# A change to a kernel

A Trainium2 kernel in raw Bass. Each change is traced through the code before it is run; then its result is given, and at the end why.

## The inputs

From the reference program:

~~~python
D_MODEL = 1024
BATCH = 1
SEQ = 512
DEPTH = 1
GRID_W = 64
CTX_LEN = 256
GLA_HEADS = 4
GLA_DK = 64
GLA_DV = 128
GLA_WIDTH = GLA_HEADS * GLA_DV
GATE_RANK = 16
GATE_NORMALIZER = 16.0
CHUNK = 64
POOL_WINDOWS = (2, 4, 8, 16)
POOL_GROUP = 128
POOL_WIDTH = POOL_GROUP * len(POOL_WINDOWS)
MIX_WIDTH = GLA_WIDTH + POOL_WIDTH
Q_COLS = GLA_HEADS * GLA_DK
K_COLS = GLA_HEADS * GLA_DK
V_COLS = GLA_WIDTH
G_COLS = GLA_WIDTH
A_COLS = 2 * GATE_RANK
P_COLS = POOL_WIDTH
OFF_K = Q_COLS
OFF_V = OFF_K + K_COLS
OFF_G = OFF_V + V_COLS
OFF_A = OFF_G + G_COLS
OFF_P = OFF_A + A_COLS
IN_COLS = OFF_P + P_COLS
N_GROUPS = 4
EXPERTS_PER_GROUP = 8
N_EXPERTS = N_GROUPS * EXPERTS_PER_GROUP
TOP_K_INNER = 2
D_EXPERT = 256
EPS = 1e-6
DEPTH_2 = 2
N_A_LAYERS = DEPTH_2 // 2
N_B_LAYERS = DEPTH_2 - N_A_LAYERS
GDN_HEADS = 8
GDN_DK = 128
GDN_DV = 128
GDN_KDIM = GDN_HEADS * GDN_DK
GDN_VDIM = GDN_HEADS * GDN_DV
QKV_DIM = 2 * GDN_KDIM + GDN_VDIM
CONV_WIDTH = 4
SB_HEADS = 8
def setup_inputs(seed=0):
    out = dict(first_inputs(seed))
    for name, value in second_inputs(seed + 1).items():
        if name != "x":
            out[name + "_2"] = value
    return out
def setup_inputs(seed=0):
    import zlib
    import numpy as np
    out = dict(_drawn_inputs(seed))
    spreads = {}
    factors = {'attn_norm_2': 5.377,
     'ffn_norm_2': 5.193,
     'gdn_o_gain_2': 8.0,
     'kv_norm_2': 23.134,
     'k_gain_2': 22.888,
     'sb_q_gain_2': 26.708}
    for name, (base, spread) in spreads.items():
        noise = np.random.default_rng([zlib.crc32(name.encode()), seed]).standard_normal(out[name].shape)
        drawn = base * np.exp(spread * noise) if base else spread * noise
        out[name] = __import__('jax').numpy.asarray(drawn.astype(out[name].dtype))
    for name, factor in factors.items():
        out[name] = (out[name] * factor).astype(out[name].dtype)
    return out
~~~

## The kernel

This version passes the check below. Parts that the changes do not touch are left out, as marked.

~~~python
from contextlib import ExitStack
import numpy as np
import concourse.bass as bass
from concourse import mybir
F32 = mybir.dt.float32
U8 = mybir.dt.uint8
F32R = mybir.dt.float32r
ALU = mybir.AluOpType
ACT = mybir.ActivationFunctionType
AX = mybir.AxisListType
P = 128
D = 1024
# ... lines 13 to 22 left out
HEADS = 8
# ... lines 24 to 45 left out
TABLES = Cols([("ident", P), ("ones", P), ("fold", 2), ("hot", 15), ("incl", P), ("strict", P), ("after", P),
# ... lines 47 to 52 left out
def tables():
    t = np.zeros((P, TABLES.n), np.float32)
    j, i = np.arange(P)[:, None], np.arange(P)[None, :]
    t[:, TABLES["ident"]] = j == i
    t[:, TABLES["ones"]] = 1
# ... lines 58 to 101 left out
def program(nc, xT, ctxT, stream, experts, small, params, heads8, wdec, table, windows, outT):
    with ExitStack() as ctx:
# ... lines 104 to 129 left out
        ps = ctx.enter_context(nc.psum_tensor("ps", [P, 8, 512], F32))
# ... lines 131 to 133 left out
        ident = tab[:, TABLES["ident"]]
        ones = tab[:, TABLES["ones"]]
# ... lines 136 to 149 left out
                    src = stream[b]
                else:
                    sp.wait_ge(blocks_done, i * SLOTS + back)
                    src = flat(stream[bass.ds(i * SLOTS + b, 1)].rearrange("a p n -> p a n"))
                sp.dma_start(ring[:, s, :], src).then_inc(block_in[s], 16)
            while issued[0] < SLOTS and issued[0] < upto_block:
                one(issued[0])
                issued[0] += 1
            turns = (upto_block - issued[0]) // SLOTS
            if turns > 1:
                with sp.Fori(0, turns) as i:
                    for j in range(SLOTS):
                        one(issued[0] + j, i)
                issued[0] += turns * SLOTS
            while issued[0] < upto_block:
                one(issued[0])
                issued[0] += 1
        def block_here(pe, b, later=None):
            v = 16 * (b // SLOTS + 1)
            pe.wait_ge(block_in[b % SLOTS], v if later is None else later * 16 + v)
            return ring[:, b % SLOTS, :]
        def dense_tile(pe, w, act, out):
            for k in range(KT):
                m = pe.matmul(out, w[:, k * P:(k + 1) * P], act[:, k, :], start=k == 0, stop=k == KT - 1)
            m.then_inc(blocks_done, 1)
        def credit(pool, sems):
            for pair in sems:
                for s in pair:
# ... lines 178 to 183 stand in the diff
                r = slice(32 * (k % 4), 32 * (k % 4) + 32)
                for half in range(2):
                    m = pe.matmul(ps[r, bank + half, :], cs[:, k, :], w[:, half * 512:(half + 1) * 512],
                                  start=k < 4, stop=k >= 4)
                m.then_inc(blocks_done, 1)
        def mod_columns(pe, mrow, bank):
            for n in range(KT):
                m = pe.matmul(ps[:, bank, 2 * n:2 * n + 2], mrow[:, n * P:(n + 1) * P], tab[:, TABLES["fold"]],
                              start=True, stop=True)
            return m
        def norm(name, src, dst, gain, shift=None, n=T, also=None, loads=None):
            with ExitStack() as st:
                sq = sb(name + "_sq", [P, KT, n], on=st)
                rs = sb(name + "_rs", [P, n], on=st)
                squared, summed, root, scaled = (sem(name + s) for s in ("_squared", "_summed", "_root", "_scaled"))
                with nc.Block() as block:
                    if loads:
                        block.sync(loads)
                    @block.scalar
                    def _(act):
                        for k in range(KT):
                            act.activation(sq[:, k, :], src[:, k, :], ACT.Square).then_inc(squared, 1)
                        act.wait_ge(root, 1)
                        act.activation(rs[:, :], rs[:, :], ACT.Sqrt).then_inc(root, 1)
                        if shift is not None:
                            for k in range(KT):
                                act.wait_ge(scaled, k + 1)
                                act.activation(dst[:, k, :], dst[:, k, :], ACT.Identity, bias=shift(k))
                    @block.tensor
                    def _(pe):
                        for k in range(KT):
                            pe.wait_ge(squared, k + 1)
                            m = pe.matmul(ps[:, 0, 0:n], ones, sq[:, k, :], start=k == 0, stop=k == KT - 1)
# ... lines 217 to 284 left out
        with nc.Block() as block:
# ... lines 286 to 303 left out
                    pool.tensor_copy(w_hi[:, n % 2, :], ring[:, s, :]).then_inc(w_rounded, 1)
                    pool.wait_ge(w_rounded, n + 1)
                    pool.tensor_tensor(ring_lo[:, s, :], ring[:, s, :], w_hi[:, n % 2, :].bitcast(F32), ALU.subtract
                                       ).then_inc(w_split, 1)
            @block.tensor
            def _(pe):
                def decays(dp):
                    if dp:
                        pe.wait_ge(z_read, 2 * dp)
                        pe.wait_ge(z_abs, 2 * dp)
                    pe.matmul(ps[:, 4, :], wd[:, dp * P:(dp + 1) * P], aT[:, 0:T], start=True, stop=True)
                    pe.matmul(ps[:, 5, 0:CTX], wd[:, dp * P:(dp + 1) * P], aT[:, T:TA],
                              start=True, stop=True).then_inc(z_sum, 1)
                def split_here(n):
                    pe.wait_ge(w_split, n + 1)
                    return w_hi[:, n % 2, :], ring_lo[:, ORDER[n] % SLOTS, :]
                pe.wait_ge(cs_ready, 1)
                pe.wait_ge(first_in, 16)
                mod_rows(pe, 0, range(KT), 0)
                for k in range(KT):
                    pe.wait_ge(squared, k + 1)
                    pe.matmul(ps[:, 6, :], ones, sq_x[:, k, :], start=k == 0, stop=k == KT - 1)
                for k in range(KT):
                    pe.wait_ge(squared, KT + k + 1)
                    m = pe.matmul(ps[:, 7, 0:CTX], ones, sq_c[:, k, :], start=k == 0, stop=k == KT - 1)
                m.then_inc(summed, 1)
                mod_rows(pe, KT, range(KT), 2)
# ... lines 331 to 336 stand in the diff
                    pe.wait_ge(h_split, k + 1)
                    m = three(pe, ps[0:32, 6, :], wa_hi[:, k, :], wa_lo[:, k, :], h_hi[:, k, :], h_lo[:, k, :],
                              k == 0, k == KT - 1)
                m.then_inc(a_sum, 1)
                for n in range(2):
                    hi, lo = split_here(n)
                    for k in range(KT):
                        c = slice(k * P, (k + 1) * P)
                        m = three(pe, ps[:, n, :], hi[:, c], lo[:, c], h_hi[:, k, :], h_lo[:, k, :],
                                  k == 0, k == KT - 1)
                    m.then_inc(blocks_done, 1)
                for k in range(KT):
                    pe.wait_ge(c_split, k + 1)
                    m = three(pe, ps[0:32, 7, 0:CTX], wa_hi[:, k, :], wa_lo[:, k, :], c_hi[:, k, :], c_lo[:, k, :],
                              k == 0, k == KT - 1)
                m.then_inc(a_sum, 1)
                pe.wait_ge(mod_ready, 2)
                pe.wait_ge(kept_act, A_C)
                pe.wait_ge(wd_in, 32)
                decays(0)
                for n in range(2, 4):
                    hi, lo = split_here(n)
                    for k in range(KT):
                        c = slice(k * P, (k + 1) * P)
                        three(pe, ps[:, n, :], hi[:, c], lo[:, c], h_hi[:, k, :], h_lo[:, k, :], k == 0, k == KT - 1)
# ... lines 362 to 367 stand in the diff
                    hi, lo = split_here(4 + b)
                    for kk in range(2):
                        k, c = 2 * b + kk, slice(kk * 512, (kk + 1) * 512)
                        for t in range(6):
                            if t < TT:
                                a_hi, a_lo = (h[:, k, t * P:(t + 1) * P] for h in (h_hi, h_lo))
                            else:
                                a_hi, a_lo = (h[:, k, (t - TT) * P:(t - TT + 1) * P] for h in (c_hi, c_lo))
                            m = three(pe, ps[:, t if t < TT else t + 2, :], a_hi, a_lo, hi[:, c], lo[:, c],
                                      k == 0, k == KT - 1)
                    m.then_inc(blocks_done, 1)
                    if b == 1:
                        decays(2)
                decays(3)
                def half_rows(j):
                    if j % 2 == 0:
                        if j == 0:
                            pe.wait_ge(kept_act, V_ACT)
                            pe.wait_ge(kept_dve, V_DVE)
                        else:
                            pe.wait_ge(row_kept, 2 + j // 2)
                    mod_rows_at(pe, j)
                def mod_rows_at(pe, j):
                    first = AP_ + 5 * j + 1
                    for r in range(4):
                        k = 4 * (j % 2) + r
                        w = block_here(pe, first + r)
                        rows = slice(32 * r, 32 * r + 32)
                        for half in range(2):
                            m = pe.matmul(ps[rows, 6 + half, :], cs[:, k, :], w[:, half * 512:(half + 1) * 512],
                                          start=k < 4, stop=k >= 4)
                        m.then_inc(blocks_done, 1)
                def columns_of(t):
                    pe.wait_ge(row_kept, 3 + t)
                    if t == 0:
                        pe.wait_ge(z_read, 8)
                        pe.wait_ge(z_abs, 8)
                    if t >= 2:
# ... lines 406 to 411 stand in the diff
                        pe.wait_ge(kept_dve, V_DVE)
                    for k in range(KT):
                        c = slice(k * P, (k + 1) * P)
                        m = three(pe, ps[:, j, :], hi[:, c], lo[:, c], h_hi[:, k, :], h_lo[:, k, :],
                                  k == 0, k == KT - 1)
                    m.then_inc(blocks_done, 1)
                    if j == 3:
                        columns_of(0)
# ... lines 420 to 425 stand in the diff
                        for t in range(TT):
                            m = three(pe, ps[:, t, :], h_hi[:, k, t * P:(t + 1) * P], h_lo[:, k, t * P:(t + 1) * P],
                                      hi[:, c], lo[:, c], k == 0, k == KT - 1)
                    m.then_inc(blocks_done, 1)
                    if b == 1:
                        columns_of(1)
                    if b == 3:
                        columns_of(2)
                    half_rows(4 + b)
                columns_of(3)
            @block.scalar
            def _(act):
                act.dma_start(par[:, :], params).then_inc(par_in, 16)
                act.dma_start(tab[:, 0:FIRST], table[:, 0:FIRST]).then_inc(first_in, 16)
                act.dma_start(res[:, :, :], xT.rearrange("(k p) t -> p k t", p=P)).then_inc(x_in, 16)
                act.dma_start(hctx[:, :, :], ctxT.rearrange("(k p) t -> p k t", p=P)).then_inc(c_in, 16)
                act.dma_start(sml[:, :], small).then_inc(sml_in, 16)
                act.dma_start(ab8[:, :], heads8).then_inc(small_in, 16)
                act.wait_ge(par_in, 16)
                act.wait_ge(cs_zero, 1)
                act.activation(cs[:, :, 0:2], par[:, PARAMS["cvec"]].rearrange("p (k c) -> p k c", c=2),
                               ACT.Silu).then_inc(cs_ready, 1)
                act.wait_ge(x_in, 16)
                for k in range(KT):
                    act.activation(sq_x[:, k, :], res[:, k, :], ACT.Square).then_inc(squared, 1)
                act.wait_ge(c_in, 16)
                for k in range(KT):
                    act.activation(sq_c[:, k, :], hctx[:, k, :], ACT.Square).then_inc(squared, 1)
# ... lines 454 to 465 left out
                def keep(out, bank, scale=1.0, width=T, rows=slice(0, P)):
                    act.activation(out, ps[rows, bank, 0:width], ACT.Copy, scale=scale).then_inc(kept_act, 1)
# ... lines 468 to 530 left out
            def _(ve):
# ... lines 532 to 544 left out
                def modulation(t, bank):
                    ve.wait_ge(mod_turned, t + 1)
                    ve.tensor_tensor(mod[:, 8 * t:8 * t + 8, :], ps[:, bank, 0:16].rearrange("p (n c) -> p n c", c=2),
# ... lines 548 to 622 left out
        with nc.Block() as block:
            @block.tensor
            def _(pe):
                def turn(n):
# ... lines 627 to 629 left out
                    for dp in range(4):
                        m = pe.transpose(ps[:, 6 + n % 2, dp * P:(dp + 1) * P], kst[:, dp, t * P:(t + 1) * P], ident)
# ... lines 632 to 757 left out
        with nc.Block() as block:
# ... lines 759 to 765 left out
            def _(pe):
# ... lines 767 to 771 left out
                def window_sums(g):
# ... lines 773 to 775 left out
                    for t in range(TT):
# ... lines 777 to 782 left out
                        m = pe.transpose(own[:, out], ptok[:, t, g * P:(g + 1) * P], ident)
# ... lines 784 to 964 left out
        with nc.Block() as block:
# ... lines 966 to 982 left out
            def _(pe):
                def logits_of(n):
# ... lines 985 to 987 left out
                    for t in range(TT):
                        m = pe.transpose(ps[:, 2 + n % 2, t * P:(t + 1) * P], hn[:, n, t * P:(t + 1) * P], ident)
# ... lines 990 to 1012 left out
                for n, x in ((KT - 1, 0), (KT, KT - 1)):
                    pe.wait_ge(x_summed, n - 1 if n < KT else KT - 2)
                    pe.wait_ge(x_squared, n)
                    m = pe.matmul(ps[64:128, 4, :], ones[:, 0:64], x_sq[:, x, :], start=x == 0, stop=x == KT - 1)
# ... lines 1017 to 1020 left out
                for t in range(TT):
                    m = pe.transpose(ps[:, 7, t * P:(t + 1) * P], lg_rows[:, t * P:(t + 1) * P], ident)
# ... lines 1023 to 1027 left out
                for b in range(TT):
                    m = pe.matmul(ps[:, 5, (b + 1) * NEXP:(TT + 1) * NEXP], ones,
# ... lines 1030 to 1087 left out
            def _(ve):
# ... lines 1089 to 1174 left out
                step(ve.tensor_tensor_scan(upto_, ones[:, 0:NEXP], more, 0.0, ALU.mult, ALU.add))
# ... lines 1176 to 1228 left out
        with nc.Block() as block:
# ... lines 1230 to 1285 left out
            def _(pe):
                def turn_tokens(s):
                    for k in range(KT):
                        m = pe.transpose(ps[:, 2 + k // 4, (k % 4) * P:(k % 4 + 1) * P],
                                         hg[:, s, k * P:(k + 1) * P], ident)
                    m.then_inc(M["turned"][s], 1)
                def up(s, part):
                    for k in part:
# ... lines 1294 to 1298 left out
                def turn_hidden(i, s):
                    pe.wait_ge(M["hid_done"][s], i + 1)
                    for f in range(2):
                        m = pe.transpose(ps[:, s, f * P:(f + 1) * P], hid[:, s, f * P:(f + 1) * P], ident)
# ... lines 1303 to 1388 left out
        Q = sb("Q", [P, HEADS, T], on=gdn)
        K = sb("K", [P, HEADS, T], on=gdn)
        Z = sb("Z", [P, HEADS, T], on=gdn)
        gcols = sb("gcols", [P, 3, TT, HEADS], on=gdn)
        egl = sb("egl", [P, HEADS, TT], on=gdn)
# ... lines 1394 to 1419 left out
        def part(x, t, h):
# ... lines 1421 to 1425 left out
        with nc.Block() as block:
# ... lines 1427 to 1432 left out
            def turns(eng, one_turn, last):
                one_turn(0, None, False)
                with eng.Fori(0, HEADS // 2 - 2) as i:
                    one_turn(i + 1, i, False)
                one_turn(HEADS // 2 - 1, HEADS // 2 - 2, True)
                last(HEADS // 2 - 1)
# ... lines 1439 to 1443 left out
            def _(pe):
# ... lines 1445 to 1457 left out
                    pe.wait_ge(spread_set, 2)
                    if t >= 2:
                        pe.wait_ge(rooted_x, t - 1)
                    for k in range(KT):
                        pe.wait_ge(squared_x, 2 * t + k // 4 + 1)
                        m = pe.matmul(ps[:, 4 + t % 2, 0:P], spread[:, k, :], j_sq[:, t % 2, k, :],
                                      start=k == 0, stop=k == KT - 1)
                    m.then_inc(mean_sum, 1)
                def everywhere(t):
                    pe.wait_ge(inverted_x, t + 1)
                    if t >= 2:
                        pe.wait_ge(scaled_x, 8 * (t - 1))
                        pe.wait_ge(fin_kept, t - 1)
                    for n in range(2):
                        m = pe.matmul(ps[:, 6 + t % 2, n * P:(n + 1) * P],
                                      tab[:, n * P // 2:n * P // 2 + 1].to_broadcast([P, P]),
                                      x_root[:, t * P:(t + 1) * P], start=True, stop=True)
                    m.then_inc(inv_out, 1)
                merge(0)
                merge(1)
                mean(0)
                merge(2)
                everywhere(0)
                mean(1)
                merge(3)
                everywhere(1)
                mean(2)
# ... lines 1485 to 1490 stand in the diff
                pe.wait_ge(fin_kept, TT)
                for k in range(KT):
                    pe.wait_ge(h_split, k // 4 + 1)
                    m = three(pe, ps[0:40, 7, :], ab_hi[:, k, :], ab_lo[:, k, :], g_hi[:, k, :], g_lo[:, k, :],
                              k == 0, k == KT - 1)
                m.then_inc(ab_done, 1)
                def turned_gates():
                    pe.wait_ge(ab_dve, 6)
                    for a in range(3):
                        for t in range(TT):
                            o = (a * TT + t) * 8
                            m = pe.transpose(ps[:, 7, o:o + 8], rows[:, a, t * P:(t + 1) * P], tab[0:8, 0:8])
                    m.then_inc(ab_tr, 1)
                def sums(u, before):
                    for j in range(2):
                        pe.wait_ge(squared[u], before * 2 + j + 1)
                        if j == 0:
                            pe.wait_ge(conved[u], before * 3 + 3)
                        else:
                            pe.wait_ge(gated_z[u], before + 1)
                        pe.matmul(ps[:, 4 * u + 2 + j, :], ones, sq[:, u, j, :], start=True, stop=True
                                  ).then_inc(summed[u], 1)
                def one_turn(t, before, final):
                    def tile(u, j):
                        if before is not None:
                            if j < 2:
                                pe.wait_ge(conved[u], before * 3 + j + 1)
                            else:
                                pe.wait_ge(mean_read[u], before * 2 + j - 1)
                        n = place_of(u, j)
                        if before is None and n == 7:
                            pe.wait_ge(ab_cols, 1)
                        pe.wait_ge(w_split, t * 8 + n + 1)
                        for k in range(KT):
                            c = slice(k * P, (k + 1) * P)
                            m = three(pe, ps[:, 4 * u + j, :], g_w[:, n % 4, c], ring_lo[:, (BG + n) % SLOTS, c],
                                      g_hi[:, k, :], g_lo[:, k, :], k == 0, k == KT - 1)
                        m.then_inc(blocks_done, 1)
                    for u in range(2):
                        tile(u, 0)
                        tile(u, 1)
                        if before is not None:
                            sums(u, before)
                    if before is None:
                        turned_gates()
                    for u in range(2):
# ... lines 1537 to 1542 stand in the diff
                    pool.wait_ge(w_rounded, t * 8 + n + 1)
                    s = (BG + n) % SLOTS
                    pool.tensor_tensor(ring_lo[:, s, :], ring[:, s, :], g_w[:, n % 4, :].bitcast(F32), ALU.subtract
                                       ).then_inc(w_split, 1)
                for n in range(4):
                    rest_of_block(0, n)
                for t in range(TT - 1):
                    for h in range(2):
                        pool.wait_ge(h_rounded, 2 * t + h + 1)
                        pool.tensor_tensor(part(g_lo, t, h), part(hn, t, h), part(g_hi, t, h).bitcast(F32), ALU.subtract
                                           ).then_inc(early_split, 1)
                for n in range(4, 8):
                    rest_of_block(0, n)
                with pool.Fori(0, HEADS // 2 - 1) as i:
                    for n in range(8):
                        rest_of_block(i + 1, n)
            @block.scalar
            def _(act):
                def round_block(t, n):
                    s = (BG + n) % SLOTS
                    act.wait_ge(block_in[s], t * 16 + 16 * ((BG + n) // SLOTS + 1))
                    act.activation(g_w[:, n % 4, :], ring[:, s, :], ACT.Copy).then_inc(w_rounded, 1)
                wab = sml[:, SMALL["wab"]].rearrange("p (k n) -> p k n", k=KT)
                act.activation(ab_hi[:, :, 0:8], wab[:, :, 8:16], ACT.Copy).then_inc(ab_rounded, 1)
                act.activation(ab_hi[:, :, 32:40], wab[:, :, 0:8], ACT.Copy).then_inc(ab_rounded, 1)
                for x in (ab_hi, ab_lo):
                    act.activation(x[:, :, 8:32], tab[:, 0:KT * 24].rearrange("p (k n) -> p k n", k=KT), ACT.Copy,
                                   scale=0.0).then_inc(ab_rounded, 1)
# ... lines 1571 to 1573 left out
                def square_x(t):
                    if t >= 2:
                        act.wait_ge(mean_sum, t - 1)
                    for h in range(2):
                        act.wait_ge(x_ready, 8 * t + 4 * h + 4)
                        act.activation(j_sq[:, t % 2, 4 * h:4 * h + 4, :], part(res, t, h), ACT.Square
# ... lines 1580 to 1584 left out
                def round_x(t):
# ... lines 1586 to 1588 left out
                    for h in range(2):
                        act.activation(part(g_hi, t, h), part(hn, t, h), ACT.Copy).then_inc(h_rounded, 1)
# ... lines 1591 to 1651 left out
            def _(ve):
# ... lines 1653 to 1658 left out
                def set_weigh(t):
                    if t >= 2:
                        ve.wait_ge(merged, 2 * (t - 1))
                    for a in range(2):
                        ve.tensor_scalar(weigh[:, t % 2, a, :], ident, wts[:, a, t, :], None, ALU.mult
# ... lines 1664 to 1709 left out
                for h in range(2):
                    ve.wait_ge(h_rounded, 2 * TT - 1 + h)
                    ve.tensor_tensor(part(g_lo, TT - 1, h), part(hn, TT - 1, h), part(g_hi, TT - 1, h).bitcast(F32),
# ... lines 1713 to 1769 left out
        KD = sb("KD", [P, HEADS, T], on=gdn)
# ... lines 1771 to 1781 left out
        S = {n: [sem(f"i_{n}{u}") for u in range(2)] for n in names}
        zeroed = sem("i_zeroed")
        NPAIR = HEADS // 2
# ... lines 1785 to 1791 left out
        with nc.Block() as block:
            @block.tensor
            def _(pe):
# ... lines 1795 to 1807 left out
                def spread_rows(p, u):
                    h = 2 * p + u
                    if p:
                        pe.wait_ge(S["kd_ready"][u], p)
                        pe.wait_ge(S["kv_ready"][u], 2 * TT * p)
                    for a in range(2):
                        m = pe.matmul(ps[:, 4 * u + a, :], tab[0:8, h:h + 1].to_broadcast([8, P]), rows[:, a, :],
                                      start=True, stop=True)
                    m.then_inc(S["spread"][u], 1)
                def pair_products(p, u):
                    h = 2 * p + u
                    pe.wait_ge(S["diff"][u], 2 * p + 1)
                    pe.wait_ge(S["exprow"][u], p + 1)
                    pe.wait_ge(S["beta"][u], p + 1)
                    four(ps[:, 4 * u, :], K[:, h, :], K[:, h, :])
                    four(ps[:, 4 * u + 1, :], K[:, h, :], Q[:, h, :]).then_inc(S["paired"][u], 1)
                def turn_t(p, u):
                    pe.wait_ge(S["dve"][u], DVES * p + 7)
                    for n in range(TT):
                        near = slice(n * H, n * H + H)
                        for b in range(2):
                            m = pe.matmul(ps[H * b:H * b + H, 4 * u, near], tT2[:, p % 2, u, near],
                                          ident[:, H * b:H * b + H], start=True, stop=True)
                    m.then_inc(S["t_tr"][u], 1)
                def turn_kv(p, u):
                    h = 2 * p + u
                    pe.wait_ge(S["t_copy"][u], p + 1)
                    for n in range(TT):
                        c = slice(n * P, (n + 1) * P)
                        pe.transpose(ps[:, 4 * u, c], K[:, h, c], ident)
                        m = pe.transpose(ps[:, 4 * u + 1, c], V[:, h, c], ident)
# ... lines 1839 to 1844 left out
                        if lv == 1:
                            pe.wait_ge(S["t_copy"][u], p + 1)
                            if p:
                                pe.wait_ge(S["fin_kept"][u], 2 * p)
                        else:
                            pe.wait_ge(S["tn_up"][u], NUPS * p + lv - 1)
                        blocks(ps[:, 4 * u + 3, TT * H:], bmT[:, u, :], tn, True, False, (1,) if last else (0, 1)
                               ).then_inc(S["m_done"][u], 1)
                    for u in range(2):
                        tT = tT2[:, p % 2, u, :]
                        pe.wait_ge(S["m_copy"][u], COPIES * p + (COPIES if last else 2 * lv))
                        if not last:
                            if lv > 1:
                                pe.wait_ge(S["tT_up"][u], TUPS * p + lv - 1)
                            blocks(ps[:, 4 * u + 3, 0:TT * H], tT, mm_[:, u, :], False, True)
                            m = blocks(ps[:, 4 * u + 2, 0:TT * H], mm_[:, u, :], tT, True, False)
                        else:
                            pe.wait_ge(S["tT_up"][u], TUPS * p + LEVELS)
                            for n in range(TT):
                                off = slice(n * P + H, n * P + P)
                                m = pe.matmul(ps[0:H, 4 * u + 2, n * H:n * H + H], mm_[:, u, off], whole[:, u, off],
                                              start=True, stop=True)
                        m.then_inc(S["xy_done"][u], 1)
                def finish(p, u):
                    h = 2 * p + u
                    pe.wait_ge(S["tT_up"][u], TUPS * (p + 1))
                    pe.wait_ge(S["kv_ready"][u], 2 * TT * (p + 1))
# ... lines 1872 to 1878 stand in the diff
                    beside = {1: spread_rows, 3: pair_products, 4: turn_t, 5: turn_kv} if p + 1 < NPAIR else {}
                    for lv in range(1, LEVELS + 1):
                        level(p, lv)
                        if lv in beside:
                            for u in both:
                                beside[lv](p + 1, u)
                    for u in both:
                        finish(p, u)
            @block.scalar
            def _(act):
                def exps(p, u):
                    act.wait_ge(S["spread"][u], p + 1)
                    if p:
                        act.wait_ge(S["qdec"][u], p)
                        act.wait_ge(S["dve"][u], DVES * p)
                    act.wait_ge(S["diff"][u], 2 * p + 1)
                    act.activation(er[:, u, :], ps[:, 4 * u, :], ACT.Exp).then_inc(S["exprow"][u], 1)
                    act.wait_ge(S["diff"][u], 2 * p + 2)
                    act.activation(dm[:, u, :], dm[:, u, :], ACT.Exp).then_inc(S["expd"][u], 1)
                def keep_t(p, u):
                    act.wait_ge(S["t_tr"][u], p + 1)
                    act.activation(tn2[:, p % 2, u, :], ps[:, 4 * u, 0:TT * H], ACT.Copy).then_inc(S["t_copy"][u], 1)
                def keep_kv(p, u):
                    h = 2 * p + u
                    act.wait_ge(S["kv_tr"][u], p + 1)
                    for a, bank, keep in ((1, 4 * u + 1, V), (2, 4 * u, K)):
                        if keep is K:
                            act.wait_ge(S["kd_ready"][u], p + 1)
                        for n in range(TT):
                            c = slice(n * P, (n + 1) * P)
                            act.activation(keep[:, h, c], ps[:, bank, c], ACT.Copy, scale=gcols[:, a, n, h:h + 1]
# ... lines 1910 to 1922 left out
                for part in (exps, keep_t, keep_kv):
                    for u in range(2):
                        part(0, u)
# ... lines 1926 to 1964 left out
            def _(ve):
# ... lines 1966 to 1987 left out
                def first_level(p, u):
# ... lines 1989 to 1999 left out
                    for b in range(2):
                        r = slice(H * b, H * b + H)
                        ve.tensor_tensor(side(t, b), ident[r, r].unsqueeze(1).to_broadcast([H, TT, H]), side(t, b),
# ... lines 2003 to 2026 left out
                for part in (difference, decays, read_products, first_level, keep_kd):
                    for u in range(2):
                        part(0, u)
# ... lines 2030 to 2054 left out
        St = sb("St", [P, HEADS, P], on=st)
        vn = sb("vn", [P, HEADS, P], on=st)
# ... lines 2057 to 2075 left out
            return slice(n * P, (n + 1) * P)
        def four_heads(x):
            return x.rearrange("p (h e) -> p h e", h=4)
        with nc.Block() as block:
            @block.sync
            def _(sp):
                load_blocks(sp, STREAM["gu0"].start + SLOTS)
            @block.tensor
            def _(pe):
                def norm_sums(n):
                    rows = slice(32 * n, 32 * n + 8)
                    for h in range(HEADS):
                        pe.wait_ge(o_squared[h // 4], n + 1)
                        m = pe.matmul(ps[rows, 4, 0:P], tab[:, hot - h:hot - h + 8], sqb[:, h, :],
                                      start=h == 0, stop=h == HEADS - 1)
                    m.then_inc(n_sum, 1)
                def norm_back(n):
                    rows = slice(32 * n, 32 * n + 8)
                    pe.wait_ge(n_inv, n + 1)
                    for g in range(2):
                        if n:
                            pe.wait_ge(z_scaled[g], n)
                        for h in range(4):
                            c = 32 * n + 4 * g + h
                            m = pe.matmul(ps[:, 6 + g, h * P:(h + 1) * P], tab[rows, c:c + 1].to_broadcast([8, P]),
                                          nrm[rows, :], start=True, stop=True)
                        m.then_inc(n_back[g], 1)
# ... lines 2103 to 2108 stand in the diff
                                          start=True, stop=True)
                        m.then_inc(ws_done[g], 1)
                    if n:
                        norm_sums(n - 1)
                    for g in range(2):
                        pe.wait_ge(vn_done[g], n + 1)
                        if n:
                            pe.wait_ge(o_squared[g], n)
                            pe.wait_ge(o_kept2[g], n)
                        for h in range(4):
                            out = ps[:, 2 + g, h * P:(h + 1) * P]
                            pe.matmul(out, St[:, 4 * g + h, :], Q[:, 4 * g + h, c], start=True, stop=False)
                            m = pe.matmul(out, vn[:, 4 * g + h, :], AT[:, 4 * g + h, c], start=False, stop=True)
                        m.then_inc(so_done[g], 1)
                        if n < TT - 1:
                            if n and g == 0:
                                pe.wait_ge(n_root, n)
                            for h in range(4):
                                m = pe.matmul(ps[:, 4 + g, h * P:(h + 1) * P], KD[:, 4 * g + h, c],
                                              vn[:, 4 * g + h, :], start=True, stop=True)
                            m.then_inc(sd_done[g], 1)
# ... lines 2130 to 2136 stand in the diff
                        c = slice(k * P, (k + 1) * P)
                        if n == 0:
                            pe.wait_ge(x_split[k // 4], TT)
                        m = three(pe, ps[:, n, :], w_hi[:, n % 2, c], w_lo[:, n % 2, c],
                                  a_hi[:, k, :], a_lo[:, k, :], k == 0, k == KT - 1)
                    m.then_inc(used, 1)
            @block.vector
            def _(ve):
                def new_values(n, g):
                    ve.wait_ge(ws_done[g], n + 1)
                    if n:
                        ve.wait_ge(sd_done[g], n)
                        ve.wait_ge(so_done[g], n)
                    ve.tensor_tensor(vn[:, hs(g), :], V[:, hs(g), chunk(n)], four_heads(ps[:, g, :]), ALU.subtract
                                     ).then_inc(vn_done[g], 1)
                def next_state(n, g):
                    ve.wait_ge(so_done[g], n + 1)
                    ve.tensor_tensor(St[:, hs(g), :], St[:, hs(g), :], egl[:, hs(g), n:n + 1].to_broadcast([P, 4, P]),
                                     ALU.mult).then_inc(s_next[g], 1)
                    ve.wait_ge(s_next[g], 2 * n + 2)
                    ve.wait_ge(sd_done[g], n + 1)
                    ve.tensor_tensor(St[:, hs(g), :], St[:, hs(g), :], four_heads(ps[:, 4 + g, :]), ALU.add
                                     ).then_inc(s_next[g], 1)
                def invert(n):
                    rows = slice(32 * n, 32 * n + 8)
                    ve.wait_ge(n_root, n + 1)
                    ve.reciprocal(nrm[rows, :], nrm[rows, :]).then_inc(n_inv, 1)
# ... lines 2164 to 2258 left out
        def feed_forward(layer, store=None):
            with ExitStack() as st:
# ... lines 2261 to 2278 left out
                with nc.Block() as block:
# ... lines 2280 to 2289 left out
                    def _(pe):
                        def tile(j, bank, i=None):
                            ahead = 0 if i is None else i * 2 * TURN
                            pe.wait_ge(blocks_done, ahead + B0 + j + 1)
                            for k in range(KT):
# ... lines 2295 to 2297 left out
                                m = three(pe, ps[:, bank, :], w_hi[:, j % 2, c], w_lo[:, j % 2, c],
# ... lines 2299 to 2303 left out
                        pe.matmul(ps[:, 7, :], ones, sq[:, 0, :], start=True, stop=True).then_inc(summed, 1)
# ... lines 2305 to 2450 left out
        Q = sb("sbQ", [P, HEADS, T], on=sbt)
        K = sb("sbK", [P, HEADS, T], on=sbt)
# ... lines 2453 to 2469 left out
        TILES, BLOCKS = 2 * HEADS, 2 * HEADS + KT
        sums_after = {5: range(0, 4), 9: range(4, 8), 13: range(8, 12), 15: range(12, 16)}
        with nc.Block() as block:
# ... lines 2473 to 2476 left out
            def _(pe):
                def sums(g):
                    for j in range(4):
                        pe.wait_ge(copied, 4 * g + j + 1)
                        pe.wait_ge(squared, 4 * g + j + 1)
                        pe.matmul(ps[:, 4 * (g % 2) + j, :], ones, sq[:, j, :], start=True, stop=True
                                  ).then_inc(summed, 1)
                for n in range(TILES):
# ... lines 2485 to 2492 left out
                    for k in range(KT):
                        c = slice(k * P, (k + 1) * P)
                        pe.wait_ge(h_split, (0 if n < HEADS else KT) + k + 1)
# ... lines 2496 to 2498 left out
                    if n == 2:
                        pe.wait_ge(x_added, KT - 1)
                        pe.matmul(ps[:, 7, :], ones, sq_x[:, 0, :], start=True, stop=True).then_inc(x_summed, 1)
# ... lines 2502 to 2520 left out
            def _(act):
# ... lines 2522 to 2537 left out
                for n in range(BLOCKS):
                    act.wait_ge(used, n + 1)
                    g, j = n // 4, n % 4
                    if n == HEADS - 1:
                        round_all("kvn", 0)
                    if n < TILES:
                        dst = (Q if g < 2 else K)[:, n % HEADS, :]
# ... lines 2545 to 2560 left out
            def _(ve):
# ... lines 2562 to 2567 left out
                def row_scales():
# ... lines 2569 to 2573 left out
                    ve.tensor_tensor(x_diag[:, :, :], x_mean[:, :].rearrange("p (t n) -> p t n", t=TT),
                                     ident.unsqueeze(1).to_broadcast([P, TT, P]), ALU.mult).then_inc(x_column, 1)
# ... lines 2576 to 2582 left out
                def normalise(n):
                    dst, gain = (Q, col("qgain")) if n < HEADS else (K, col("kgain"))
# ... lines 2585 to 2587 left out
                    d = dst[:, n % HEADS, :]
# ... lines 2589 to 2592 left out
                for n in range(BLOCKS):
                    g, j = n // 4, n % 4
                    if n == HEADS - 1:
# ... lines 2596 to 2603 left out
                    for m in sums_after.get(n, ()):
                        ve.wait_ge(summed, m + 1)
                        if m >= HEADS:
                            ve.wait_ge(normed, m - HEADS + 1)
                        which = 0 if m < HEADS else 1
# ... lines 2609 to 2631 left out
        with nc.Block() as block:
            @block.tensor
            def _(pe):
# ... lines 2635 to 2656 left out
                        for at, wide in ((0, 512), (512, 512), (1024, 256)):
                            one(at, minus_from, at, wide)
                        one(512, minus_all, P, 384)
                        one(1024, minus_all, 2 * P, 256)
                        one(896, minus_all, 3 * P, P)
                        one(512 + P, minus_all, 1024, 256)
                        one(512 + 2 * P, minus_all, 896, P)
                        return one(1024 + P, minus_all, 896, P)
                    pe.wait_ge(hi_done, h + 1)
                    take(sp_hi)
                    pe.wait_ge(lo_done, h + 1)
                    take(sp_lo).then_inc(rest_done, 1)
                def values(h):
                    pe.wait_ge(att_done, h + 1)
                    if h >= 2:
                        pe.wait_ge(o_kept, h - 1)
                    out = ps[:, 6 + h % 2, :]
                    for a in range(TT):
                        own = slice(a * P, (a + 1) * P)
                        m = pe.matmul(out[:, own], V[:, a, h, :], att[:, h % 2, own], start=a == 0, stop=False,
                                      skip_group_check=True)
                        if a < TT - 1:
                            at, wide = SIDE[a]
                            m = pe.matmul(out[:, T - wide:T], V[:, a, h, :], att[:, h % 2, at:at + wide], start=False,
                                          stop=False, skip_group_check=True)
                    m.then_inc(o_done, 1)
                scores(0)
# ... lines 2684 to 2689 stand in the diff
                values(HEADS - 1)
            @block.scalar
            def _(act):
                act.preload_act_table_set("natural_log_exp_and_others")
                def falls(h):
                    act.wait_ge(z_done, h + 1)
                    if h >= 2:
                        act.wait_ge(sp_done, h - 1)
                    act.activation(ln[:, h % 2, :], packed_ps(h), ACT.Abs).then_inc(abs_done, 1)
                    act.wait_ge(abs_done, h + 1)
                    act.activation(ln[:, h % 2, :], ln[:, h % 2, :], ACT.Exp, scale=-1.0).then_inc(exp_done, 1)
                def logs(h):
                    act.wait_ge(exp_done, h + 1)
                    act.activation(ln[:, h % 2, :], ln[:, h % 2, :], ACT.Ln, bias=1.0).then_inc(ln_done, 1)
                def weights(h):
                    act.wait_ge(rest_done, h + 1)
                    if h >= 2:
                        act.wait_ge(o_done, h - 1)
                    act.activation(att[:, h % 2, :], packed_ps(h), ACT.Exp).then_inc(att_done, 1)
                def keep(h):
                    act.wait_ge(o_done, h + 1)
                    act.activation(Q[:, h, :], ps[:, 6 + h % 2, :], ACT.Copy).then_inc(o_kept, 1)
                falls(0)
                logs(0)
                for h in range(HEADS):
                    if h + 1 < HEADS:
                        falls(h + 1)
                    weights(h)
                    if h + 1 < HEADS:
# ... lines 2719 to 2721 left out
                keep(HEADS - 1)
            @block.vector
            def _(ve):
                strict = tab[:, TABLES["strict"]]
                ve.tensor_copy(eye[:, :], ident).then_inc(masks_set, 1)
                ve.tensor_scalar(hide[:, :], strict, FAR, -FAR, ALU.mult, ALU.add).then_inc(masks_set, 1)
                ve.tensor_scalar(minus_from[:, :], strict, 1.0, -1.0, ALU.mult, ALU.add).then_inc(masks_set, 1)
                ve.tensor_scalar(minus_all[:, :], ones, -1.0, None, ALU.mult).then_inc(masks_set, 1)
                for h in range(HEADS):
# ... lines 2731 to 2797 left out
~~~

## The check

Each version is built for the chip and then run in the instruction-level simulator with its race detector on. The run must end, and the outputs must be finite and agree with the reference within bounds. A version can fail by a data race, a semaphore race, a deadlock, NaN or inf, wrong values, a read of memory that it has not written, or a refusal by the build. The simulator fills memory that was never written with NaN and refuses most reads of bytes that still belong to an earlier tile.

## Change 1, to the kernel above

~~~diff
--- before.py
+++ after.py
@@ -178,6 +178,9 @@
                     pool.sem_inc(s, 1)
         def apart(eng):
             eng.wait_ge(small_in, 16)
+        def idle_products(pe, n, bank):
+            for _ in range(n):
+                pe.matmul(ps[:, bank, 0:P], ident, ones, start=True, stop=True)
         def mod_rows(pe, first, part, bank):
             for k in part:
                 w = block_here(pe, first + k)
@@ -331,6 +334,7 @@
                 for i in range(2):
                     pe.wait_ge(row_kept, i + 1)
                     mod_columns(pe, row1[:, i, :], 4 + i).then_inc(mod_turned, 1)
+                idle_products(pe, 24, 2)
                 pe.wait_ge(root, 2)
                 pe.wait_ge(wa_split, 1)
                 for k in range(KT):
@@ -362,6 +366,7 @@
                         m = three(pe, ps[:, 4 + n, 0:CTX], hi[:, c], lo[:, c], c_hi[:, k, :], c_lo[:, k, :],
                                   k == 0, k == KT - 1)
                     m.then_inc(blocks_done, 1)
+                idle_products(pe, 15, 0)
                 decays(1)
                 pe.wait_ge(kept_act, K_X)
                 for b in range(4):
@@ -406,6 +411,8 @@
                         pe.wait_ge(mod_ready, 2 + t - 1)
                     mod_columns(pe, row2[:, t % 2, :], 4 + t % 2).then_inc(mod_turned, 1)
                 for j in range(4):
+                    if j == 1:
+                        idle_products(pe, 10, 1)
                     hi, lo = split_here(8 + j)
                     if j == 0:
                         pe.wait_ge(kept_act, V_ACT)
@@ -420,6 +427,8 @@
                     half_rows(j)
                 pe.wait_ge(kept_act, G_ACT)
                 for b in range(4):
+                    if b == 0:
+                        idle_products(pe, 7, 0)
                     hi, lo = split_here(12 + b)
                     for kk in range(2):
                         k, c = 2 * b + kk, slice(kk * 512, (kk + 1) * 512)
@@ -1485,6 +1494,7 @@
                 everywhere(2)
                 mean(3)
                 everywhere(3)
+                idle_products(pe, 15, 4)
                 pe.wait_ge(ab_split, 2)
                 pe.wait_ge(early_split, 6)
                 pe.wait_ge(scaled_x, 8 * TT)
@@ -1537,6 +1547,7 @@
                         tile(u, 2)
                         tile(u, 3)
                 turns(pe, one_turn, lambda before: [sums(u, before) for u in range(2)])
+                idle_products(pe, 68, 0)
             @block.gpsimd
             def _(pool):
                 def rest_of_block(t, n):
@@ -1872,7 +1883,13 @@
                     four(ps[:, 4 * u + 2, :], whole[:, u, :], V[:, h, :])
                     four(ps[:, 4 * u + 3, :], K[:, h, :], whole[:, u, :]).then_inc(S["fin_done"][u], 1)
                 both = range(2)
-                for part in (spread_rows, pair_products, turn_t, turn_kv):
+                for u in both:
+                    spread_rows(0, u)
+                idle_products(pe, 12, 2)
+                for u in both:
+                    pair_products(0, u)
+                idle_products(pe, 20, 2)
+                for part in (turn_t, turn_kv):
                     for u in both:
                         part(0, u)
                 for p in range(NPAIR):
@@ -2103,6 +2120,8 @@
                 for n in range(TT):
                     c = chunk(n)
                     for g in range(2):
+                        if n == 0 and g == 0:
+                            idle_products(pe, 10, 0)
                         pe.wait_ge(s_next[g], 2 * n + 1)
                         for h in range(4):
                             m = pe.matmul(ps[:, g, h * P:(h + 1) * P], K[:, 4 * g + h, c], St[:, 4 * g + h, :],
@@ -2130,7 +2149,9 @@
                     if n:
                         norm_back(n - 1)
                 norm_sums(TT - 1)
+                idle_products(pe, 6, 0)
                 norm_back(TT - 1)
+                idle_products(pe, 12, 0)
                 for n in range(KT):
                     pe.wait_ge(blocks_done, BGO + n + 1)
                     for k in range(KT):
@@ -2684,6 +2705,10 @@
                 for h in range(HEADS):
                     if h + 1 < HEADS:
                         scores(h + 1)
+                    if h == 0:
+                        idle_products(pe, 14, 6)
+                    if h == HEADS - 1:
+                        idle_products(pe, 10, 3 * (h - 1) % 6)
                     rests(h)
                     if h:
                         values(h - 1)
~~~

### Trace

1. Hunks in order.
- Helper `idle_products(pe, n, bank)`: n matmuls of `ident` and `ones` into `ps[:, bank, 0:P]`, start and stop both true, no waits, no increments.
- First block: 24 into bank 2, 15 into bank 0, 10 into bank 1 at `j == 1`, 7 into bank 0 at `b == 0`.
- GDN projection block: 15 into bank 4 after `everywhere(3)`, 68 into bank 0 after `turns(...)`.
- Pair block: the part loop is unrolled, with 12 and 20 into bank 2.
- State block: 10 into bank 0 at n = g = 0, then 6 and 12 into bank 0 around `norm_back(TT - 1)`.
- Attention block: 14 into bank 6 at `h == 0`, 10 into bank `3 * (h - 1) % 6` at `h == HEADS - 1`.

2. Operands. Both are [128, 128] slices of `tab`, in SBUF. `ones` already multiplies fp32 tiles, and `ident` is already a matmul operand in `turn_t`. The output is 128 fp32 columns, inside one 2 KiB bank. By the Trainium skill's PSUM page, a start matmul overwrites its columns and clears the written bits of the whole bank. Each call therefore needs its bank to hold no unread result and no open group. The first call comes after `pe.wait_ge(first_in, 16)`, which already serves the `ones` products.

3. 24 into bank 2. `mod_rows(pe, KT, range(KT), 2)` fills banks 2 and 3. The loop just before waits `row_kept` 1 and 2, and the second keep appears to be that of banks 2 and 3. The next writer of bank 2 is tile n = 2, with a fresh start. The keep itself is in left-out lines.

4. 15 into bank 0, before `decays(1)`. Bank 0 holds tile n = 0. Has it been copied out? The only `kept_act` wait since then is `A_C`; the `K_X` wait comes after the idle products. PE produces a, tile 0, tile 1, then the context a. If ACT keeps in that order, `A_C` includes tile 0. The ACT order and the constants are left out, so this stays a residual risk and not a finding.

5. 10 into bank 1 at j = 1. At j = 0 PE has waited `kept_act` V_ACT and `kept_dve` V_DVE, the guard under which bank 1 is rewritten at j = 1 anyway. `half_rows(0)` touches banks 6 and 7. Seven into bank 0 at b = 0 follow `kept_act` G_ACT, and the next real writer of bank 0 has no further bank guard either, only `split_here`.

6. 15 into bank 4. `mean(0)` and `mean(2)` use bank 4. Mean 2 must have been read for its root before its inverse exists, and `everywhere(2)` waits `inverted_x` 3, while `everywhere(3)` waits 4. Bank 4 is read out by then. Its next writer is `tile(1, 0)`.

7. 68 into bank 0 after the turns. The last reader of bank 0 is the convolution of u = 0, j = 0, in turn 3. The `last` call runs `sums(0, 3)`, which waits `conved[0]` 3*3 + 3 = 12. Rewriting bank 0 at that turn needs only 3*3 + 1 = 10 by the rule in `tile`. The sums are in banks 2, 3, 6 and 7, which are untouched.

8. Pair block. `spread_rows(0, u)` writes banks 0, 1, 4 and 5, and so does `pair_products`. Is anything in bank 2 at this time? Its printed PE writers are `level` (`4 * u + 2`) and `finish`, both later; `turn_t` and `turn_kv` use 4u and 4u + 1. The order of the four parts is unchanged, and `both` is defined above its use.

9. State block. At n = 0, g = 0 nothing in this block has written bank 0. At the tail, bank 0 holds the n = 3 product for g = 0, read by `new_values(3, 0)`, and PE has waited `vn_done[0]` 4 before the last `so_done`. `norm_sums` uses bank 4 and `norm_back` uses 6 and 7. The next bank 0 write is output tile n = 0 with start, issued later on the same in-order PE stream.

10. Attention, h = 0. `values(h)` writes bank 6 + h % 2, first at `values(0)` in trip h = 1, with start at a = 0. Scores sit in the other six banks, three per head going by the 1280 packed columns. Bank 6 is free, so the 14 products do no harm.

11. Attention, h = 7. The bank is 3 * 6 % 6 = 18 % 6 = 0. Whose bank is it? Heads alternate between banks 0..2 and 3..5, so bank 0 belongs to even heads, here head 6. `packed_ps` is left out, but the `3 * (h - 1) % 6` form matches this layout.

12. Run PE on the last trips.
- h = 6: `scores(7)`, `rests(6)` ending with `then_inc(rest_done, 1)` (value 7), then `values(5)`, which waits `att_done` 6 and `o_kept` 4.
- h = 7: no scores, then the ten products into bank 0, `rests(7)`, `values(6)` waiting `att_done` 7.

ACT runs `weights(6)`: it waits `rest_done` 7 and reads `packed_ps(6)` into `att[:, 0, :]`, incrementing `att_done` to 7. Does anything PE has waited for before the ten products imply `att_done` 7? The `values(5)` wait stops at 6, meaning head 5. `scores(7)` comes before `rests(6)`, so it cannot wait for a read that needs `rest_done` 7. The wait on `att_done` 7 is in `values(6)`, behind the idle products.

13. So the products write bank 0, columns 0:128, while ACT's Exp of head 6 may be reading it. Nothing orders the pair, and both touch the same bank and quadrants, which the PSUM page names a collision. If the products land first, the weights become exp of 1 there. Were the bank layout swapped, bank 0 would hold head 7's unfinished scores instead, also live.

14. Weighing. The unordered access in trip h = 7 follows from printed waits and holds on every schedule. The bank 0 question in step 4 is only possible. Wrong values could accompany the fault, but the detector should report the unordered PE write against the ACT read first. The forecast is a data race on PSUM bank 0 in the attention block.

Verdict before the run: it fails with a data race (chance of passing: 4 in 100).

### Result

The version failed with a data race.

~~~text
PsumBankConflict: PSUM bank conflict (core 0): Activation READ(ps) and the earlier PE WRITE(ps) both use PSUM bank 0, partitions 0-31, and nothing orders them: the earlier instruction is PE instruction #7120 and engine Activation is only synchronized with PE instructions through #7110.
Prior Instruction I-11863 :  PE Matmult out=[dt.float32@ps_set:[[4096, 128], [1, 128]]] in=[dt.float32@tab_set+128:[[5330, 128], [1, 128]], dt.float32@tab_set:[[5330, 128], [1, 128]]] start_tensor_calc=True stop_tensor_calc=True tile_size=(128, 128) tile_position=(0, 0) 
Current Instruction I-11992 : ACT Activation wait:S[a_o_done]>=5 out=[dt.float32@a_att_set:[[2560, 128], [1, 1280]]] in=[dt.float32@ps_set:[[4096, 128], [1, 1280]], 0, 1, 0] func=ActivationFunctionType.Exp  update:S[a_att_done]++1
~~~

## Trying a fix

Steps 12 and 13 found this fault. The ACT read waiting `a_o_done` >= 5 is `weights(6)`; the PE write of 128 columns from `tab` is an idle product at `h == HEADS - 1`. PE #7120 lies past #7110, the last PE instruction ACT is synchronized with. The repair must wait for `att_done` 7 first.

~~~diff
--- before.py
+++ after.py
@@ -2709,4 +2709,5 @@
                         idle_products(pe, 14, 6)
                     if h == HEADS - 1:
+                        pe.wait_ge(att_done, h)
                         idle_products(pe, 10, 3 * (h - 1) % 6)
                     rests(h)
~~~

With h = 7 the wait asks for `att_done` 7, which `weights(6)` gives after reading banks 0 to 2. It needs only `rest_done` 7 and `o_done` 5, both issued by PE earlier, so no cycle is visible. The increment to 8 needs `rests(7)`, behind the wait. The simulator had already run past the earlier idle products without a conflict. A report made only at the end, such as wrong values, remains a small risk. Chance of passing: 91 in 100.

The patched version passed the check.

The pass confirms that waiting for `att_done` 7 before the ten products closes the race. It does not test the earlier calls one by one, and the patched version was not run on a chip. This cures the fault and keeps all the products. The printed lines do not show whether `rests(7)` could start before head 6's read ends: the start of `rests` and the vector code that feeds it are left out.

"It needs only `rest_done` 7 and `o_done` 5" is false: ACT runs `falls(7)` first, with its `z_done` 8 and `sp_done` 6. "The repair must wait" is too narrow: bank 6 after `o_kept` 5 would serve.

## Why change 1 failed

The deciding rule is an ordering between two engines on one bank and quadrant. It is in the message and, in the Trainium skill, on its PSUM page. Before the change, PE wrote nothing to head 6's banks after `rests(6)` in this block.

A chip could be harmed too. That page says a TensorE write against a ScalarE read of one bank and quadrant at the same time raises `PSUM_COLLISION` with wrong reads. Without overlap in time, products landing first would still replace head 6's values in those columns with 1 before the Exp. Not run on a chip.

The trace in hindsight. The forecast was right. Steps 11 to 13 decided it, and they hold. Step 11 rested on the left-out `packed_ps`, and the printed input at offset 0, 1280 wide, settles that layout. Step 4 left bank 0 before `decays(1)` open because the ACT order and `A_C` are left out. The patched version keeps those 15 products and passes, which settles that doubt for the checker only. Steps 3 and 6 also leaned on left-out keeps or reads, and the same pass covers them.

To carry over. When filler matmuls are added to a PSUM bank that a pipelined loop shares, find the other engine's last read of that bank and check that the read is ordered before the filler. A PE wait ahead of the filler, on that read's increment or on one that comes only after the read, does this; a wait in a call that follows the filler does not.
